# Transformer block: delta-rule mixer, window attention, product-key experts, gated embedding

A Trainium2 kernel in Tile, and a series of changes to it. Each change is traced through the code, then its result is given.

`project` normalizes the input and multiplies it by the weights, each float32 value split into a high and a low `F32R` part, and stores the projections in DRAM tiles. `mix` runs `deltanet` and `swa` per 128-row block, and `retrieve` finds 16 experts per token and head. Blocks in `ABLK` gather their expert rows by indirect DMA in a Python generator, `job`, while blocks in `BBLK` go through `dense`, which runs all experts with a gate matrix `gd`. `final` adds the gated embedding and the last norm. No semaphore is written by hand: each tile takes one of its tag's slots at its first write, and the framework derives all waits from the tiles' accesses.

## The inputs

The reference program's inputs, by name, type and shape:

~~~text
x: float32 [1, 1024, 1024]
p: float32 [1, 1, 1024, 256]
positions: int32 [1, 1024]
mix_norm: float32 [1, 1024]
w_in: float32 [1, 1024, 2824]
conv_w: float32 [1, 4, 1536]
dn_dt_bias: float32 [1, 4]
dn_a_log: float32 [1, 4]
dn_out_norm: float32 [1, 128]
attn_sinks: float32 [1, 8]
w_out: float32 [1, 1024, 1024]
ffn_norm: float32 [1, 1024]
peer_wq: float32 [1, 1024, 2048]
peer_keys: float32 [1, 8, 2, 128, 128]
peer_u: float32 [1, 16384, 1024]
peer_v: float32 [1, 16384, 1024]
ple_norm: float32 [1, 1024]
ple_gate: float32 [1, 1024, 1024]
ple_proj: float32 [1, 256, 1024]
final_norm: float32 [1024]
~~~

## The kernel

This version passes the check below.

~~~python
from contextlib import ExitStack
import concourse.bass as bass
import concourse.tile as tile
from concourse import mybir
from concourse._compat import with_exitstack
F32 = mybir.dt.float32
F32R = mybir.dt.float32r
BF = mybir.dt.bfloat16
I32 = mybir.dt.int32
U32 = mybir.dt.uint32
AF = mybir.ActivationFunctionType
ALU = mybir.AluOpType
AX = mybir.AxisListType.X
PSUM = bass.MemoryType.PSUM
DRAM = bass.MemoryType.DRAM
P = 128
T = 1024
NBLK = 8
D = 1024
DK = 8
NE = 128
EPS = 1e-6
NEG = -3.0e38
GROUPS = [[0, 1], [2, 3], [4, 5], [6, 7]]
ABLK = [0, 6, 7]
BBLK = [1, 2, 3, 4, 5]
NA = len(ABLK)
GC = 4
TB = 32
GBUF = 3
GPRE = 256
CONSTS = ["ident", "ui", "sl", "ones", "iota", "mp"] + [f"bm{l}" for l in range(7)]
def _consts():
    import numpy as np
    r = np.arange(P)
    parts = [np.eye(P), r[:, None] <= r[None, :], r[:, None] > r[None, :], np.ones((P, P)),
             np.broadcast_to(r[None, :], (P, P)), r[None, :] > r[:, None]]
    for l in range(7):
        s = 1 << l
        same = (r[:, None] // (2 * s)) == (r[None, :] // (2 * s))
        parts.append(same & (r[:, None] % (2 * s) >= s) & (r[None, :] % (2 * s) < s))
    sel = np.zeros((P, 8 + 50 + 16 + 16 + 16))
    sel[:, :8] = (500000.0 ** (-np.arange(0, 16, 2) / 16)).astype(np.float32)
    widths = [16 // (a + 1) for a in range(16)]
    starts = np.concatenate([[0], np.cumsum(widths)[:-1]])
    sel[:, 58:74] = starts
    sel[:, 74:90] = np.concatenate([[0], np.diff(starts)])
    sel[:, 90:106] = np.arange(16)
    return np.concatenate([np.concatenate(parts, axis=1), sel], axis=1).astype(np.float32)
@with_exitstack
def block_kernel(ctx: ExitStack, tc, I, out, dbg=None):
    nc = tc.nc
    V, S, G, PE = nc.vector, nc.scalar, nc.gpsimd, nc.tensor
    NB = NBLK - NA
    NT = NB * P
    def copy(o, i, **k):
        return S.activation(o, i, AF.Copy, **k)
    def tt(o, a, b, op):
        return V.tensor_tensor(o, a, b, op)
    def stt(o, a, s, b, op0, op1, **k):
        return V.scalar_tensor_tensor(o, a, s, b, op0, op1, **k)
    def bc(ap, axis, n):
        u = ap.unsqueeze(axis)
        shape = list(u.shape)
        shape[axis] = n
        return u.to_broadcast(shape)
    cp = ctx.enter_context(tc.tile_pool(name="cp", bufs=1))
    dr = ctx.enter_context(tc.tile_pool(name="dr", bufs=1, space=DRAM))
    gp = ctx.enter_context(tc.tile_pool(name="gp", bufs=GBUF))
    banks = {}
    def psum(es, **tags):
        banks.clear()
        pool = es.enter_context(tc.tile_pool(name="ps" + "".join(tags), bufs=1, space=PSUM))
        for t, n in tags.items():
            banks[t] = (pool, n)
    def bank(tag, shape=None):
        pool, n = banks[tag]
        t = pool.tile([P, 512], F32, tag=tag, name="bk_" + tag, bufs=n)
        if shape is None:
            return t
        n = 1
        for s in shape:
            n *= s
        v = t[:, :n]
        if len(shape) == 2:
            v = v.rearrange("p (a b) -> p a b", a=shape[0])
        return v
    cst = cp.tile([P, I["consts"].shape[1]], F32, name="cst")
    nc.sync.dma_start(cst, I["consts"])
    C = {n: cst[:, i * P:(i + 1) * P] for i, n in enumerate(CONSTS)}
    sel = cst[:, len(CONSTS) * P:]
    sel_b = cp.tile([P, 48], BF, name="sel_b")
    nc.vector.tensor_copy(sel_b, sel[:, 58:106])
    ident, UI, SL, ones, iota = (C[n] for n in ("ident", "ui", "sl", "ones", "iota"))
    def mm(o, l, r, start=True, stop=True):
        PE.matmul(o, l, r, start=start, stop=stop)
    def tr(o, i):
        PE.transpose(o, i, ident)
    def mm3(o, lh, ll, rh, rl, first, last):
        mm(o, lh, rh, first, False)
        mm(o, lh, rl, False, False)
        mm(o, ll, rh, False, last)
    x1d = dr.tile([NBLK, P, D], F32, name="x1d")
    h2d = dr.tile([max(NA, 1), P, D], F32, name="h2d")
    h2Td = [dr.tile([P, DK, NT], F32, name=f"h2Td{i}") for i in range(2)]
    gd = dr.tile([NT // TB, P, NE, TB], F32, name="gd")
    eidx = cp.tile([P, max(NA, 1), P], I32, name="eidx")
    gate_a = cp.tile([P, max(NA, 1), P], F32, name="gate_a")
    def rsqrt(pool, dst, src, scale, n):
        v = pool.tile([P, n], F32, tag=f"rsv{n}", name="rs_v")
        i = pool.tile([P, n], I32, tag=f"rsi{n}", name="rs_i")
        t = pool.tile([P, n], F32, tag=f"rst{n}", name="rs_t")
        V.tensor_scalar(v, src, scale, EPS, op0=ALU.mult, op1=ALU.add)
        V.tensor_scalar(i, v.bitcast(I32), 1, None, op0=ALU.logical_shift_right)
        V.tensor_scalar(i, i, -1.0, 1597463007.0, op0=ALU.mult, op1=ALU.add)
        y = i.bitcast(F32)
        for it in range(3):
            tt(t, y, y, ALU.mult)
            stt(t, t, -0.5, v, ALU.mult, ALU.mult)
            stt(dst if it == 2 else y, t, 1.5, y, ALU.add, ALU.mult)
    def transpose_split(tag, src, hi, lo, cols):
        for j in range(2):
            pt = bank(tag, [4, P])
            for i in range(4):
                tr(pt[:, i, :], src[:, (4 * j + i) * P:(4 * j + i + 1) * P])
            copy(hi[:, 4 * j:4 * j + 4, cols], pt)
            tt(lo[:, 4 * j:4 * j + 4, cols], pt, hi[:, 4 * j:4 * j + 4, cols], ALU.subtract)
    def split(raw, hi, lo):
        copy(hi, raw)
        tt(lo, raw, hi, ALU.subtract)
    qkvn = dr.tile([NBLK, P, 12, P], F32, name="qkvn")
    zcn = dr.tile([NBLK, P, 1280], F32, name="zcn")
    gall = cp.tile([P, NBLK, 4], F32, name="gall")
    ball = cp.tile([P, NBLK, 4], F32, name="ball")
    egall = cp.tile([P, 3, NBLK, 4], F32, name="egall")
    cos = cp.tile([P, NBLK, 8], F32, name="cos")
    sin = cp.tile([P, NBLK, 8], F32, name="sin")
    woc = [dr.tile([8, P, 4, 256], F32, name=f"woc{i}") for i in range(2)]
    wqc = [dr.tile([16, P, DK, P], F32, name=f"wqc{i}") for i in range(2)]
    wgc = [dr.tile([DK, P, D], F32, name=f"wgc{i}") for i in range(2)]
    prd = dr.tile([NBLK, P, D], F32, name="prd")
    def row(pool, key, n):
        t = pool.tile([P, n], F32, name=key)
        nc.sync.dma_start(t, I[key].partition_broadcast(P))
        return t
    def norm(pool, tag, xt, w, bufs):
        h = pool.tile([P, D], F32, tag=tag, name="h", bufs=bufs)
        ss = pool.tile([P, 1], F32, tag=tag + "ss", name="ss")
        S.activation(h, xt, AF.Square, accum_out=ss)
        rs = pool.tile([P, 1], F32, tag=tag + "rs", name="rs")
        rsqrt(pool, rs, ss, 1.0 / D, 1)
        stt(h, xt, rs, w, ALU.mult, ALU.mult)
        return h
    def project():
        with ExitStack() as es:
            c1 = es.enter_context(tc.tile_pool(name="c1", bufs=1))
            wp = es.enter_context(tc.tile_pool(name="wp", bufs=4))
            sm = es.enter_context(tc.tile_pool(name="sm", bufs=2))
            psum(es, acc=4, tp=4)
            def weights(src, shape):
                hi = wp.tile(shape, F32R, tag="whi", name="whi")
                lo = wp.tile(shape, F32R, tag="wlo", name="wlo")
                raw = wp.tile(shape, F32, tag="wraw", name="wraw")
                nc.sync.dma_start(raw, src)
                split(raw, hi, lo)
                return hi, lo
            mixw = row(c1, "mix_norm", D)
            hTh = c1.tile([P, DK, T], F32R, name="hTh")
            hTl = c1.tile([P, DK, T], F32R, name="hTl")
            for b in range(NBLK):
                xt = sm.tile([P, D], F32, tag="xt", name="xt", bufs=3)
                nc.sync.dma_start(xt, I["x"][b * P:(b + 1) * P, :])
                transpose_split("tp", norm(sm, "h", xt, mixw, 2), hTh, hTl, slice(b * P, (b + 1) * P))
            convw = c1.tile([P, 12, 4], F32, name="convw")
            nc.sync.dma_start(convw, I["convw"])
            onorm = row(c1, "out_norm", P)
            V.tensor_scalar(onorm, onorm, 0.5, None, op0=ALU.mult)
            dtb = row(c1, "dt_bias", 4)
            nea = row(c1, "a_log", 4)
            S.activation(nea, nea, AF.Exp)
            V.tensor_scalar(nea, nea, -1.0, None, op0=ALU.mult)
            def cached(src, shape, dst):
                hi, lo = weights(src, shape)
                G.dma_start(dst[0], hi.bitcast(F32))
                G.dma_start(dst[1], lo.bitcast(F32))
            def cached_tile(i):
                if i < 8:
                    ti, dh = i // 2, i % 2
                    cached(I["wo"][4 * dh:4 * dh + 4, :, ti * 256:(ti + 1) * 256].rearrange("k p c -> p k c"),
                           [P, 4, 256], [w[i] for w in woc])
                elif i < 24:
                    cached(I["wq"][i - 8], [P, DK, P], [w[i - 8] for w in wqc])
                else:
                    cached(I["wg"][i - 24], [P, D], [w[i - 24] for w in wgc])
            def projected():
                wps = [weights(I["wp"][k], [P, D]) for k in range(2)]
                pts = [weights(I["pT"][k], [P, T]) for k in range(2)]
                for b in range(NBLK):
                    pr = sm.tile([P, D], F32, tag="craw", name="pr")
                    for j in range(2):
                        pp_ = bank("acc")
                        cs = slice(j * 512, (j + 1) * 512)
                        for k in range(2):
                            ts_ = slice(b * P, (b + 1) * P)
                            mm3(pp_, pts[k][0][:, ts_], pts[k][1][:, ts_], wps[k][0][:, cs], wps[k][1][:, cs],
                                k == 0, k == 1)
                        copy(pr[:, cs], pp_, scale=0.5)
                    G.dma_start(prd[b], pr)
            for ct in range(12):
                wh, wl = weights(I["wc"][ct], [P, DK, P])
                if ct >= 1:
                    for i in range((ct - 1) * 32 // 11, ct * 32 // 11):
                        cached_tile(i)
                raw = sm.tile([P, 3 + T], F32, tag="craw", name="craw")
                V.memset(raw[:, :3], 0.0)
                for n in range(2):
                    pc = bank("acc")
                    cs = slice(n * 512, (n + 1) * 512)
                    for dk in range(DK):
                        mm3(pc, wh[:, dk], wl[:, dk], hTh[:, dk, cs], hTl[:, dk, cs], dk == 0, dk == DK - 1)
                    copy(raw[:, 3 + n * 512:3 + (n + 1) * 512], pc)
                acc = sm.tile([P, T], F32, tag="cacc", name="cacc")
                copy(acc, raw[:, 3:], scale=convw[:, ct, 3:4])
                for j in (2, 1, 0):
                    stt(acc, raw[:, j:j + T], convw[:, ct, j:j + 1], acc, ALU.mult, ALU.add)
                th = raw[:, 3:]
                S.activation(th, acc, AF.Tanh, scale=0.5)
                stt(acc, th, 1.0, acc, ALU.add, ALU.mult)
                qs = sm.tile([P, NBLK, P], F32, tag="cst", name="cst")
                for n in range(2):
                    pt = bank("tp", [4, P])
                    for i in range(4):
                        b = 4 * n + i
                        tr(pt[:, i, :], acc[:, b * P:(b + 1) * P])
                    copy(qs[:, 4 * n:4 * n + 4], pt)
                G.dma_start(qkvn[:, :, ct, :].rearrange("b p c -> p b c"), qs)
            ba = c1.tile([P, NBLK, 8], F32, name="ba")
            for ti in range(5):
                w = 264 if ti == 4 else 256
                c0 = ti * 256
                whs = [weights(I["wr"][4 * dh:4 * dh + 4, :, c0:c0 + w].rearrange("k p c -> p k c"), [P, 4, w])
                       for dh in range(2)]
                for b in range(NBLK):
                    pc = bank("acc", [w])
                    bs_ = slice(b * P, (b + 1) * P)
                    for dk in range(DK):
                        wh, wl = whs[dk // 4]
                        mm3(pc, hTh[:, dk, bs_], hTl[:, dk, bs_], wh[:, dk % 4], wl[:, dk % 4],
                            dk == 0, dk == DK - 1)
                    zt = sm.tile([P, 256], F32, tag="zt", name="zt", bufs=4)
                    if ti < 2:
                        S.activation(zt, pc, AF.Tanh, scale=0.5)
                        stt(zt, zt, 1.0, pc, ALU.add, ALU.mult)
                        zv = zt.rearrange("p (a b) -> p a b", b=P)
                        tt(zv, zv, bc(onorm, 1, 2), ALU.mult)
                    else:
                        copy(zt, pc[:, :256])
                    if ti == 4:
                        copy(ba[:, b, :], pc[:, 256:264])
                    G.dma_start(zcn[b, :, c0:c0 + 256], zt)
            S.activation(ball, ba[:, :, 0:4], AF.Exp, scale=-1.0)
            V.tensor_scalar(ball, ball, 1.0, None, op0=ALU.add)
            V.reciprocal(ball, ball)
            av = c1.tile([P, NBLK, 4], F32, name="av")
            tt(av, ba[:, :, 4:8], bc(dtb, 1, NBLK), ALU.add)
            stt(gall, av, -1.0, av, ALU.mult, ALU.max)
            S.activation(gall, gall, AF.Exp, scale=-1.0)
            V.tensor_scalar(gall, gall, 1.0, None, op0=ALU.add)
            S.activation(gall, gall, AF.Ln)
            stt(gall, av, 0.0, gall, ALU.max, ALU.add)
            tt(gall, gall, bc(nea, 1, NBLK), ALU.mult)
            pe = bank("acc", [3, NBLK * 4])
            gf = gall.rearrange("p a b -> p (a b)")
            mm(pe[:, 0], UI, gf)
            mm(pe[:, 1], SL, gf)
            mm(pe[:, 2], ones, gf)
            S.activation(egall.rearrange("p a b c -> p a (b c)"), pe, AF.Exp)
            rope_tables(sm, cos, sin)
            projected()
    def mix():
        with ExitStack() as es:
            c2 = es.enter_context(tc.tile_pool(name="c2", bufs=1))
            bg = es.enter_context(tc.tile_pool(name="bg", bufs=1))
            wp = es.enter_context(tc.tile_pool(name="wp2", bufs=4))
            sm = es.enter_context(tc.tile_pool(name="sm2", bufs=2))
            dn = es.enter_context(tc.tile_pool(name="dn", bufs=1))
            psum(es, dn=2, sw=2, s3=2, gm=2)
            ffnw = row(c2, "ffn_norm", D)
            sink = row(c2, "sinks", 8)
            state = {}
            dn_state = [c2.tile([P, 4, P], F32, name=f"dnS{i}") for i in range(2)]
            V.memset(dn_state[0], 0.0)
            def weights(src, shape):
                hi = wp.tile(shape, F32R, tag="whi", name="whi")
                lo = wp.tile(shape, F32R, tag="wlo", name="wlo")
                nc.sync.dma_start(hi.bitcast(F32), src[0])
                nc.sync.dma_start(lo.bitcast(F32), src[1])
                return hi, lo
            def pair(name, n):
                t = bg.tile([P, 2, DK, n], F32R, tag=name, name=name)
                return t[:, 0], t[:, 1]
            mts = {}
            def mixers(gi):
                grp = GROUPS[gi]
                mTh, mTl = mts[gi] = pair("mT", len(grp) * P)
                for bi, b in enumerate(grp):
                    cols = slice(bi * P, (bi + 1) * P)
                    deltanet(sm, dn, dn_state, b, qkvn[b], zcn[b], gall[:, b], ball[:, b],
                             egall[:, :, b], mTh, mTl, cols)
                    swa(sm, dn, state, b, zcn[b], cos, sin, sink, mTh, mTl, cols)
            def retrieve(gi):
                grp = GROUPS[gi]
                nb = len(grp)
                N = nb * P
                mTh, mTl = mts[gi]
                xts = []
                for bi, b in enumerate(grp):
                    xt = sm.tile([P, D], F32, tag="xt", name="x1")
                    nc.sync.dma_start(xt, I["x"][b * P:(b + 1) * P, :])
                    xts.append(xt)
                for ti in range(4):
                    cs = slice(ti * 256, (ti + 1) * 256)
                    pcs = [bank("s3", [256]) for _ in range(nb)]
                    for dh in range(4):
                        wh, wl = weights([w[ti * 2 + dh // 2][:, 2 * (dh % 2):2 * (dh % 2) + 2] for w in woc],
                                         [P, 2, 256])
                        for bi in range(nb):
                            bs_ = slice(bi * P, (bi + 1) * P)
                            for k in range(2):
                                dk = 2 * dh + k
                                mm3(pcs[bi], mTh[:, dk, bs_], mTl[:, dk, bs_], wh[:, k], wl[:, k],
                                    dk == 0, dk == DK - 1)
                    for bi in range(nb):
                        tt(xts[bi][:, cs], pcs[bi], xts[bi][:, cs], ALU.add)
                h2h, h2l = pair("h2", N)
                for bi, b in enumerate(grp):
                    xt = xts[bi]
                    bs_ = slice(bi * P, (bi + 1) * P)
                    G.dma_start(x1d[b], xt)
                    h = norm(sm, "h", xt, ffnw, 1)
                    if b in ABLK:
                        G.dma_start(h2d[ABLK.index(b)], h)
                    transpose_split("s3", h, h2h, h2l, bs_)
                    if b in BBLK:
                        t0 = (b - BBLK[0]) * P
                        G.dma_start(h2Td[0][:, :, t0:t0 + P], h2h.bitcast(F32)[:, :, bs_])
                        G.dma_start(h2Td[1][:, :, t0:t0 + P], h2l.bitcast(F32)[:, :, bs_])
                tv = [sm.tile([P, 16, 16], F32, tag="tv", name="tv") for _ in grp]
                tiu = [sm.tile([P, 16, 16], U32, tag="tiu", name="tiu") for _ in grp]
                for q4 in range(4):
                    qT = []
                    keysT = sm.tile([P, 4, P], F32, tag="keysT", name="keysT", bufs=1)
                    nc.sync.dma_start(keysT, I["keysT"][:, 4 * q4:4 * q4 + 4])
                    for q in range(4 * q4, 4 * q4 + 4):
                        whs = [weights([w[q][:, 4 * dh:4 * dh + 4] for w in wqc], [P, 4, P]) for dh in range(2)]
                        pq = bank("s3", [N])
                        for dk in range(DK):
                            wh, wl = whs[dk // 4]
                            mm3(pq, wh[:, dk % 4], wl[:, dk % 4], h2h[:, dk], h2l[:, dk], dk == 0, dk == DK - 1)
                        qt = sm.tile([P, N], F32, tag="qt", name="qt", bufs=5)
                        copy(qt, pq)
                        qT.append(qt)
                    for bi in range(nb):
                        pk = bank("s3", [4, P])
                        for i in range(4):
                            mm(pk[:, i], qT[i][:, bi * P:(bi + 1) * P], keysT[:, i])
                        sc = sm.tile([P, 4, P], F32, tag="sc", name="sc", bufs=2)
                        copy(sc, pk)
                        for i in range(4):
                            first_topk(dn, sc[:, i], tv[bi][:, 4 * q4 + i], tiu[bi][:, 4 * q4 + i])
                for bi, b in enumerate(grp):
                    topk(sm, dn, bg, b, tv[bi], tiu[bi])
            mixers(0)
            for gi in range(len(GROUPS)):
                if gi + 1 < len(GROUPS):
                    mixers(gi + 1)
                retrieve(gi)
            for _ in range(GPRE):
                next(job, None)
    def rope_tables(pool, cos, sin):
        n = NBLK * 8
        pi = pool.tile([P, NBLK], I32, name="pos_i", bufs=1)
        nc.sync.dma_start(pi, I["pos"])
        pf = pool.tile([P, NBLK], F32, name="pos_f", bufs=1)
        V.tensor_copy(pf, pi)
        f = lambda nm: pool.tile([P, NBLK, 8], F32, tag=nm, name=nm, bufs=1)
        r, k, kl, t = f("rp_r"), f("rp_k"), f("rp_kl"), f("rp_t")
        kh = pool.tile([P, NBLK, 8], F32R, name="rp_kh", bufs=1)
        ki = pool.tile([P, NBLK, 8], I32, name="rp_ki", bufs=1)
        tt(r, bc(pf, 2, 8), bc(sel[:, 0:8], 1, NBLK), ALU.mult)
        import math
        two_pi = 2 * math.pi
        from fractions import Fraction
        parts = []
        exact = Fraction(3141592653589793238462643383279502884197, 10 ** 39) * 2
        left = exact
        for i in range(5):
            e = 0
            v = left
            while v >= 2:
                v /= 2
                e += 1
            while v < 1:
                v *= 2
                e -= 1
            q = Fraction(int(v * 2048), 2048) * (Fraction(2) ** e)
            parts.append(float(q))
            left -= q
        V.tensor_scalar(k, r, 1.0 / two_pi, None, op0=ALU.mult)
        V.tensor_copy(ki, k)
        V.tensor_copy(k, ki)
        V.tensor_copy(kh, k)
        tt(kl, k, kh, ALU.subtract)
        for c in parts:
            stt(r, kh.bitcast(F32), -c, r, ALU.mult, ALU.add)
            stt(r, kl, -c, r, ALU.mult, ALU.add)
        V.tensor_scalar(k, r, 1.0 / two_pi, 12582912.0, op0=ALU.mult, op1=ALU.add)
        V.tensor_scalar(k, k, -12582912.0, None, op0=ALU.add)
        for c in parts[:4]:
            stt(r, k, -c, r, ALU.mult, ALU.add)
        lim = 3.1415925
        V.tensor_scalar(t, r, lim, -lim, op0=ALU.min, op1=ALU.max)
        S.activation(sin, t, AF.Sin)
        V.tensor_scalar(r, r, math.pi / 2, None, op0=ALU.add)
        V.tensor_scalar(k, r, math.pi, None, op0=ALU.is_gt)
        for c in parts[:3]:
            stt(r, k, -c, r, ALU.mult, ALU.add)
        V.tensor_scalar(t, r, lim, -lim, op0=ALU.min, op1=ALU.max)
        S.activation(cos, t, AF.Sin)
    def deltanet(sm, dn, dn_state, b, qkv_d, zc_d, g, beta, eg, mTh, mTl, cols):
        def t4(tag, bufs=1):
            return dn.tile([P, 4, P], F32, tag=tag, name=tag, bufs=bufs)
        qkv = dn.tile([P, 12, P], F32, tag="qkv", name="qkv")
        nc.sync.dma_start(qkv, qkv_d)
        zs = t4("zs")
        nc.sync.dma_start(zs.rearrange("p a b -> p (a b)"), zc_d[:, 0:512])
        sq = dn.tile([P, 8], F32, tag="sq", name="sq", bufs=2)
        junk = dn.tile([P, P], F32, tag="junk", name="junk", bufs=1)
        for i in range(8):
            S.activation(junk, qkv[:, i], AF.Square, accum_out=sq[:, i:i + 1])
        rq = dn.tile([P, 8], F32, tag="rq", name="rq", bufs=2)
        rsqrt(dn, rq, sq, 0.25, 8)
        V.tensor_scalar(rq[:, 0:4], rq[:, 0:4], 0.5 * float(P) ** -0.5, None, op0=ALU.mult)
        V.tensor_scalar(rq[:, 4:8], rq[:, 4:8], 0.5, None, op0=ALU.mult)
        cf = dn.tile([P, 4, 4], F32, tag="cf", name="cf", bufs=2)
        tt(cf[:, 0], rq[:, 0:4], eg[:, 0], ALU.mult)
        tt(cf[:, 1], rq[:, 4:8], eg[:, 1], ALU.mult)
        tt(cf[:, 2], rq[:, 4:8], eg[:, 0], ALU.mult)
        tt(cf[:, 2], cf[:, 2], beta, ALU.mult)
        V.tensor_scalar(cf[:, 3], beta, 0.5, None, op0=ALU.mult)
        def scaled(tag, base, col, bufs=1):
            t = t4(tag, bufs)
            for h in range(4):
                copy(t[:, h], qkv[:, base + h], scale=col[:, h:h + 1])
            return t
        def transposed(src, tag, bufs=1):
            p_ = bank("dn", [4, P])
            for h in range(4):
                tr(p_[:, h], src[:, h])
            t = t4(tag, bufs)
            copy(t, p_)
            return t
        kn = scaled("nat", 4, rq[:, 4:8], 2)
        kT = transposed(kn, "kT")
        qn = scaled("nat", 0, rq[:, 0:4], 2)
        qT = transposed(qn, "qT")
        qg = scaled("nat", 0, cf[:, 0], 2)
        qgT = transposed(qg, "qgT")
        kd = scaled("kd", 4, cf[:, 1])
        kb = scaled("kb", 4, cf[:, 2])
        vb = scaled("vb", 8, cf[:, 3])
        slg = t4("B", 2)
        tt(slg, bc(SL, 1, 4), bc(g, 2, P), ALU.mult)
        pd = bank("dn", [4, P])
        for h in range(4):
            mm(pd[:, h], UI, slg[:, h])
        A = t4("A")
        S.activation(A, pd, AF.Exp)
        pdt = bank("dn", [4, P])
        for h in range(4):
            mm(pdt[:, h], slg[:, h], UI)
        aq = t4("aq")
        S.activation(aq, pdt, AF.Exp)
        tt(aq, aq, bc(UI, 1, 4), ALU.mult)
        pkk = bank("dn", [4, P])
        for h in range(4):
            mm(pkk[:, h], kT[:, h], kT[:, h])
        for h in range(4):
            stt(A[:, h], pkk[:, h], beta[:, h:h + 1], A[:, h], ALU.mult, ALU.mult)
        pqk = bank("dn", [4, P])
        for h in range(4):
            mm(pqk[:, h], kT[:, h], qT[:, h])
        tt(aq, pqk, aq, ALU.mult)
        B = t4("B", 2)
        tt(B, A, bc(C["bm0"], 1, 4), ALU.mult)
        pbt = bank("dn", [4, P])
        for h in range(4):
            tr(pbt[:, h], B[:, h])
        X = t4("X")
        Y = t4("Y", 2)
        tt(X, bc(ident, 1, 4), B, ALU.subtract)
        tt(Y, bc(ident, 1, 4), pbt, ALU.subtract)
        for l in range(1, 7):
            B = t4("B", 2)
            tt(B, A, bc(C[f"bm{l}"], 1, 4), ALU.mult)
            pq = bank("dn", [4, P])
            for h in range(4):
                mm(pq[:, h], B[:, h], Y[:, h])
            Q = t4("kT")
            copy(Q, pq)
            py = bank("dn", [4, P])
            for h in range(4):
                mm(py[:, h], X[:, h], Q[:, h])
            Yn = t4("Y", 2)
            tt(Yn, Y, py, ALU.subtract)
            if l < 6:
                px = bank("dn", [4, P])
                for h in range(4):
                    tr(px[:, h], Yn[:, h])
                X = t4("X")
                copy(X, px)
            Y = Yn
        pw = bank("dn", [4, P])
        for h in range(4):
            mm(pw[:, h], kb[:, h], Y[:, h])
        nw = t4("qT")
        copy(nw, pw, scale=-1.0)
        S0, S1 = dn_state[b % 2], dn_state[(b + 1) % 2]
        pv = bank("dn", [4, P])
        for h in range(4):
            mm(pv[:, h], Y[:, h], vb[:, h], True, False)
            mm(pv[:, h], nw[:, h], S0[:, h], False, True)
        vn = t4("nat", 2)
        copy(vn, pv)
        pS = bank("dn", [4, P])
        for h in range(4):
            mm(pS[:, h], kd[:, h], vn[:, h])
        for h in range(4):
            stt(S1[:, h], S0[:, h], eg[:, 2, h:h + 1], pS[:, h], ALU.mult, ALU.add)
        po = bank("dn", [4, P])
        for h in range(4):
            mm(po[:, h], qgT[:, h], S0[:, h], True, False)
            mm(po[:, h], aq[:, h], vn[:, h], False, True)
        so = dn.tile([P, 4], F32, tag="so", name="so", bufs=2)
        for h in range(4):
            S.activation(junk, po[:, h], AF.Square, accum_out=so[:, h:h + 1])
        ro = dn.tile([P, 4], F32, tag="ro", name="ro", bufs=2)
        rsqrt(dn, ro, so, 1.0 / P, 4)
        for h in range(4):
            stt(zs[:, h], po[:, h], ro[:, h:h + 1], zs[:, h], ALU.mult, ALU.mult)
        pt = bank("dn", [4, P])
        for h in range(4):
            tr(pt[:, h], zs[:, h])
        copy(mTh[:, 0:4, cols], pt)
        tt(mTl[:, 0:4, cols], pt, mTh[:, 0:4, cols], ALU.subtract)
    def swa(sm, dn, state, b, zc_d, cos, sin, sink, mTh, mTl, cols):
        qk = dn.tile([P, 12, 64], F32, tag="qk", name="qk", bufs=1)
        nc.sync.dma_start(qk.rearrange("p a b -> p (a b)"), zc_d[:, 512:1280])
        x1, x2 = qk[:, 0:10, 0:8], qk[:, 0:10, 8:16]
        cb, sb = bc(cos[:, b], 1, 10), bc(sin[:, b], 1, 10)
        r = dn.tile([P, 4, 10, 8], F32, tag="rope", name="rope")
        tt(r[:, 0], x1, cb, ALU.mult)
        tt(r[:, 1], x2, sb, ALU.mult)
        tt(r[:, 2], x2, cb, ALU.mult)
        tt(r[:, 3], x1, sb, ALU.mult)
        tt(x1, r[:, 0], r[:, 1], ALU.subtract)
        tt(x2, r[:, 2], r[:, 3], ALU.add)
        pt = bank("sw", [4, P])
        for j in range(4):
            tr(pt[:, j], qk[:, 2 * j:2 * j + 2].rearrange("p a b -> p (a b)"))
        qT = dn.tile([P, 4, P], F32, tag="sqT", name="sqT")
        copy(qT, pt)
        pk = bank("sw", [P])
        tr(pk, qk[:, 8:10].rearrange("p a b -> p (a b)"))
        kz = dn.tile([P, 2, P], F32, tag="kz", name="kz", bufs=3)
        vz = dn.tile([P, 2, P], F32, tag="vz", name="vz", bufs=3)
        G.memset(kz, 0.0)
        G.memset(vz, 0.0)
        copy(kz[0:64, 0], pk[0:64])
        copy(kz[64:128, 1], pk[64:128])
        for kv in range(2):
            G.tensor_copy(vz[:, kv, 64 * kv:64 * kv + 64], qk[:, 10 + kv])
        prev = state.get("kv")
        s = dn.tile([P, 8, P], F32, tag="s", name="s")
        for j in range(4):
            p_ = bank("sw")
            pv = p_.rearrange("p (w k t) -> p w k t", w=2, k=2)
            for kv in range(2):
                mm(pv[:, 0, kv], qT[:, j], kz[:, kv])
                if prev is not None:
                    mm(pv[:, 1, kv], qT[:, j], prev[0][:, kv])
            sj = s[:, 2 * j:2 * j + 2]
            copy(sj, pv[:, 0])
            if prev is not None:
                V.copy_predicated(sj, bc(MP.bitcast(U32), 1, 2), pv[:, 1])
            else:
                V.copy_predicated(sj, bc(MP.bitcast(U32), 1, 2), bc(negt, 1, 2).to_broadcast([P, 2, P]))
        mx = dn.tile([P, 8], F32, tag="mx", name="mx", bufs=2)
        V.tensor_reduce(mx, s, AX, ALU.max)
        nm = dn.tile([P, 8], F32, tag="nm", name="nm", bufs=2)
        stt(nm, mx, 0.125, sink, ALU.mult, ALU.max)
        es = dn.tile([P, 8], F32, tag="es", name="es", bufs=2)
        tt(es, sink, nm, ALU.subtract)
        S.activation(es, es, AF.Exp)
        V.tensor_scalar(nm, nm, -1.0, None, op0=ALU.mult)
        den = dn.tile([P, 8], F32, tag="den", name="den", bufs=2)
        for h in range(8):
            S.activation(s[:, h], s[:, h], AF.Exp, bias=nm[:, h:h + 1], scale=0.125, accum_out=den[:, h:h + 1])
        tt(den, den, es, ALU.add)
        V.reciprocal(den, den)
        tt(s, s, bc(den, 2, P), ALU.mult)
        po = bank("sw", [4, P])
        pof = po.rearrange("p a b -> p (a b)")
        for kv in range(2):
            pa = bank("sw", [4, P])
            for j in range(4):
                tr(pa[:, j], s[:, 2 * j + kv])
            ac = dn.tile([P, 4, P], F32, tag="ac", name="ac", bufs=2)
            tt(ac, pa, bc(UI, 1, 4), ALU.mult)
            mm(pof, vz[:, kv], ac.rearrange("p a b -> p (a b)"), kv == 0, prev is None and kv == 1)
            if prev is not None:
                ap_ = dn.tile([P, 4, P], F32, tag="ac", name="ap", bufs=2)
                tt(ap_, pa, bc(SL, 1, 4), ALU.mult)
                mm(pof, prev[1][:, kv], ap_.rearrange("p a b -> p (a b)"), False, kv == 1)
        copy(mTh[:, 4:8, cols], po)
        tt(mTl[:, 4:8, cols], po, mTh[:, 4:8, cols], ALU.subtract)
        state["kv"] = (kz, vz)
    MP = C["mp"]
    negt = cp.tile([P, 1], F32, name="negt")
    V.memset(negt, NEG)
    def first_topk(dn, sc, v, iu):
        V.max(out=v[:, 0:8], in_=sc)
        V.max_index(out=iu[:, 0:8], in_max=v[:, 0:8], in_values=sc)
        r = dn.tile([P, P], F32, tag="tkr", name="tkr", bufs=2)
        V.match_replace(out=r, in_to_replace=v[:, 0:8], in_values=sc, imm_value=NEG)
        V.max(out=v[:, 8:16], in_=r)
        V.max_index(out=iu[:, 8:16], in_max=v[:, 8:16], in_values=r)
    def topk(sm, dn, bg, b, v, iu):
        ix = dn.tile([P, 8, 2, 16], BF, tag="tix", name="tix")
        V.tensor_copy(ix.rearrange("p h t k -> p (h t) k"), iu)
        vv = v.rearrange("p (h t) k -> p h t k", t=2)
        cand = dn.tile([P, 8, 50], F32, tag="cand", name="cand")
        o = 0
        for a in range(8):
            w = 16 // (a + 1)
            tt(cand[:, :, o:o + w], vv[:, :, 0, a:a + 1].to_broadcast([P, 8, w]), vv[:, :, 1, 0:w], ALU.add)
            o += w
        tt(cand[:, :, o:o + 8], vv[:, :, 0, 8:16], vv[:, :, 1, 0:1].to_broadcast([P, 8, 8]), ALU.add)
        bs = dn.tile([P, 8, 16], F32, tag="bs", name="bs")
        pu = dn.tile([P, 8, 16], U32, tag="pu", name="pu")
        for h in range(8):
            c = cand[:, h]
            V.max(out=bs[:, h, 0:8], in_=c)
            V.max_index(out=pu[:, h, 0:8], in_max=bs[:, h, 0:8], in_values=c)
            V.match_replace(out=c, in_to_replace=bs[:, h, 0:8], in_values=c, imm_value=NEG)
            V.max(out=bs[:, h, 8:16], in_=c)
            V.max_index(out=pu[:, h, 8:16], in_max=bs[:, h, 8:16], in_values=c)
        pos = dn.tile([P, P], BF, tag="pos", name="pos")
        V.tensor_copy(pos, pu.rearrange("p a b -> p (a b)"))
        dx = dn.tile([P, 8, 16], BF, tag="dx", name="dx")
        V.tensor_copy(dx[:, :, 0:1], ix[:, :, 0, 0:1])
        tt(dx[:, :, 1:16], ix[:, :, 0, 1:16], ix[:, :, 0, 0:15], ALU.subtract)
        i1 = dn.tile([P, P], F32, tag="i1", name="i1")
        i2 = dn.tile([P, P], F32, tag="i2", name="i2")
        for hh in range(2):
            big = sm.tile([P, 2, 64, 16], BF, tag="get3", name="get3", bufs=1)
            ge, t3 = big[:, 0], big[:, 1]
            ks = slice(64 * hh, 64 * hh + 64)
            ps_ = pos[:, ks]
            def summed(dst, x):
                tt(x[:, :, 0:8], x[:, :, 0:8], x[:, :, 8:16], ALU.add)
                tt(x[:, :, 0:4], x[:, :, 0:4], x[:, :, 4:8], ALU.add)
                tt(x[:, :, 0:2], x[:, :, 0:2], x[:, :, 2:4], ALU.add)
                tt(dst, x[:, :, 0], x[:, :, 1], ALU.add)
            def by_head(x):
                return x.rearrange("p (h k) a -> p h k a", h=4)
            tt(ge, bc(ps_, 2, 16), bc(sel_b[:, 0:16], 1, 64), ALU.is_ge)
            tt(by_head(t3), by_head(ge), bc(dx[:, 4 * hh:4 * hh + 4], 2, 16), ALU.mult)
            summed(i1[:, ks], t3)
            tt(t3, ge, bc(sel_b[:, 16:32], 1, 64), ALU.mult)
            st = dn.tile([P, 64], BF, tag="st", name="st")
            summed(st, t3)
            tt(st, ps_, st, ALU.subtract)
            tt(ge, bc(st, 2, 16), bc(sel_b[:, 32:48], 1, 64), ALU.is_equal)
            tt(by_head(t3), by_head(ge), bc(ix[:, 4 * hh:4 * hh + 4, 1], 2, 16), ALU.mult)
            summed(i2[:, ks], t3)
        ga = gate_a[:, ABLK.index(b)] if b in ABLK else dn.tile([P, P], F32, tag="ga", name="ga")
        gv = ga.rearrange("p (h k) -> p h k", k=16)
        tt(gv, bs, bs[:, :, 0:1].to_broadcast([P, 8, 16]), ALU.subtract)
        S.activation(gv, gv, AF.Exp)
        gs = dn.tile([P, 8], F32, tag="gs", name="gs")
        V.tensor_reduce(gs, gv, AX, ALU.add)
        V.reciprocal(gs, gs)
        tt(gv, gv, bc(gs, 2, 16), ALU.mult)
        if b in ABLK:
            stt(eidx[:, ABLK.index(b)], i1, 128.0, i2, ALU.mult, ALU.add)
            return
        pt = bank("gm", [4, P])
        tr(pt[:, 0], i1)
        tr(pt[:, 1], i2)
        tr(pt[:, 2], ga)
        tT = dn.tile([P, 3, P], F32, tag="tT", name="tT")
        copy(tT, pt[:, 0:3])
        NTK = 4
        for tb in range(P // TB):
            stage = bg.tile([P, NE, TB], F32, tag="stage", name="stage")
            for t8 in range(TB // NTK):
                c0 = tb * TB + t8 * NTK
                o1 = dn.tile([P, NTK, P], F32, tag="o1", name="o1", bufs=2)
                o2 = dn.tile([P, NTK, P], F32, tag="o2", name="o2", bufs=2)
                tt(o1, bc(iota, 1, NTK), bc(tT[:, 0, c0:c0 + NTK], 2, P), ALU.is_equal)
                tt(o2, bc(iota, 1, NTK), bc(tT[:, 1, c0:c0 + NTK], 2, P), ALU.is_equal)
                for i in range(NTK):
                    copy(o2[:, i], o2[:, i], scale=tT[:, 2, c0 + i:c0 + i + 1])
                for q in range(NTK // 4):
                    pg = bank("gm", [4, P])
                    for i in range(4):
                        mm(pg[:, i], o2[:, 4 * q + i], o1[:, 4 * q + i])
                    t0 = t8 * NTK + 4 * q
                    copy(stage[:, :, t0:t0 + 4].rearrange("p e t -> p t e"), pg)
            G.dma_start(gd[(b - BBLK[0]) * (P // TB) + tb], stage)
    def gather_block(a):
        b = ABLK[a]
        h2n = gp.tile([P, D], F32, tag="hacc", name="h2n", bufs=1)
        nc.sync.dma_start(h2n, h2d[a])
        dots = gp.tile([P, P], F32, tag="dots", name="dots", bufs=1)
        def rows(tab, s):
            r = gp.tile([P, D], F32, tag="rows", name="rows")
            G.indirect_dma_start(out=r, out_offset=None, in_=tab,
                                 in_offset=bass.IndirectOffsetOnAxis(ap=eidx[:, a, s:s + 1], axis=0))
            return r
        for s in range(P):
            u = rows(I["u"], s)
            V.tensor_tensor_reduce(out=u, in0=u, in1=h2n, op0=ALU.mult, op1=ALU.add, scale=1.0, scalar=0.0,
                                   accum_out=dots[:, s:s + 1])
            yield
        w = dots
        S.activation(w, dots, AF.Gelu_apprx_tanh)
        tt(w, w, gate_a[:, a], ALU.mult)
        acc = gp.tile([P, D], F32, tag="hacc", name="acc", bufs=1)
        nc.sync.dma_start(acc, x1d[b])
        for s in range(P):
            v = rows(I["v"], s)
            stt(acc, v, w[:, s:s + 1], acc, ALU.mult, ALU.add)
            yield
        nc.sync.dma_start(x1d[b], acc)
    def gather_job():
        for a in range(NA):
            yield from gather_block(a)
    def dense(xB):
        with ExitStack() as es:
            pp = es.enter_context(tc.tile_pool(name="pp", bufs=1))
            up = es.enter_context(tc.tile_pool(name="up", bufs=2))
            vp = es.enter_context(tc.tile_pool(name="vp", bufs=2))
            psum(es, u=4, y=4)
            hT = [pp.tile([P, DK, NT], F32R, name=f"hT{i}") for i in range(2)]
            for i in range(2):
                nc.sync.dma_start(hT[i].bitcast(F32), h2Td[i])
            nc.sync.dma_start(xB, x1d[BBLK[0]:BBLK[0] + NB].rearrange("b p d -> p b d"))
            nparts = (NT + 511) // 512
            step = (NT // nparts + TB - 1) // TB * TB
            parts = [(n0, min(step, NT - n0)) for n0 in range(0, NT, step)]
            total = NA * 2 * P - GPRE
            done = 0
            for cg in range(NE // GC):
                Gt = vp.tile([P, NT // TB, GC, TB], F32, tag="Gt", name="Gt", bufs=1)
                nc.sync.dma_start(Gt.rearrange("p t g k -> p t (g k)"),
                                  gd[:, :, cg * GC:(cg + 1) * GC, :].rearrange("t p g k -> p t (g k)"))
                vs, ws = [], []
                for ci in range(GC):
                    c = cg * GC + ci
                    ur = up.tile([P, DK, P], F32, tag="ur", name="ur")
                    nc.sync.dma_start(ur, I["uT"][c])
                    uh = up.tile([P, DK, P], F32R, tag="uh", name="uh")
                    ul = up.tile([P, DK, P], F32R, tag="ul", name="ul")
                    split(ur, uh, ul)
                    vr = vp.tile([P, D], F32, tag="vr", name="vr")
                    nc.sync.dma_start(vr, I["v"][c * P:(c + 1) * P, :])
                    vh = vp.tile([P, D], F32R, tag="vh", name="vh", bufs=GC + 1)
                    vl = vp.tile([P, D], F32R, tag="vl", name="vl", bufs=GC + 1)
                    split(vr, vh, vl)
                    vs.append((vh, vl))
                    wh = vp.tile([P, NT], F32R, tag="wh", name="wh", bufs=GC + 1)
                    wl = vp.tile([P, NT], F32R, tag="wl", name="wl", bufs=GC + 1)
                    for n0, n in parts:
                        pa = bank("u", [n])
                        for dk in range(DK):
                            mm3(pa, uh[:, dk], ul[:, dk], hT[0][:, dk, n0:n0 + n], hT[1][:, dk, n0:n0 + n],
                                dk == 0, dk == DK - 1)
                        ge = vp.tile([P, n], F32, tag="ge", name="ge")
                        S.activation(ge, pa, AF.Gelu_apprx_tanh)
                        g3 = ge.rearrange("p (t k) -> p t k", k=TB)
                        tt(g3, g3, Gt[:, n0 // TB:(n0 + n) // TB, ci, :], ALU.mult)
                        copy(wh[:, n0:n0 + n], ge)
                        tt(wl[:, n0:n0 + n], ge, wh[:, n0:n0 + n], ALU.subtract)
                    ws.append((wh, wl))
                    want = total * (c + 1) // NE
                    while done < want and next(job, "end") != "end":
                        done += 1
                for bi in range(NB):
                    for j in range(2):
                        cs = slice(j * 512, (j + 1) * 512)
                        py = bank("y")
                        for ci in range(GC):
                            (vh, vl), (wh, wl) = vs[ci], ws[ci]
                            ts_ = slice(bi * P, (bi + 1) * P)
                            mm3(py, wh[:, ts_], wl[:, ts_], vh[:, cs], vl[:, cs], ci == 0, ci == GC - 1)
                        tt(xB[:, bi, cs], py, xB[:, bi, cs], ALU.add)
            for _ in job:
                pass
    def final(xB):
        with ExitStack() as es:
            cf = es.enter_context(tc.tile_pool(name="fc", bufs=1))
            wg = [cf.tile([P, DK, D], F32R, name=f"wg{i}") for i in range(2)]
            fp = es.enter_context(tc.tile_pool(name="fp", bufs=2))
            psum(es, g=4, tp=4)
            for i in range(2):
                for k in range(DK):
                    nc.sync.dma_start(wg[i][:, k].bitcast(F32), wgc[i][k])
            plew = row(cf, "ple_norm", D)
            finw = row(cf, "final_norm", D)
            for b in ABLK + BBLK:
                if b in ABLK:
                    xt = fp.tile([P, D], F32, tag="xt", name="xt")
                    nc.sync.dma_start(xt, x1d[b])
                else:
                    xt = xB[:, b - BBLK[0]]
                pr = fp.tile([P, D], F32, tag="pr", name="pr")
                nc.sync.dma_start(pr, prd[b])
                h = norm(fp, "h", xt, plew, 2)
                hh = fp.tile([P, DK, P], F32R, tag="hh", name="hh")
                hl = fp.tile([P, DK, P], F32R, tag="hl", name="hl")
                transpose_split("tp", h, hh, hl, slice(0, P))
                for j in range(2):
                    cs = slice(j * 512, (j + 1) * 512)
                    pg = bank("g")
                    for dk in range(DK):
                        mm3(pg, hh[:, dk], hl[:, dk], wg[0][:, dk, cs], wg[1][:, dk, cs],
                            dk == 0, dk == DK - 1)
                    gt = fp.tile([P, 512], F32, tag="gt", name="gt")
                    S.activation(gt, pg, AF.Tanh, scale=0.5)
                    stt(gt, gt, 1.0, pr[:, cs], ALU.add, ALU.mult)
                    tt(xt[:, cs], gt, xt[:, cs], ALU.add)
                o = norm(fp, "h", xt, finw, 2)
                nc.sync.dma_start(out[b * P:(b + 1) * P, :], o)
    project()
    job = gather_job()
    mix()
    with tc.tile_pool(name="xB", bufs=1) as xp:
        xB = xp.tile([P, NB, D], F32, name="xB")
        dense(xB)
        final(xB)
def _host(inputs):
    import numpy as np
    c = np.ascontiguousarray
    a = {k: np.asarray(v) for k, v in inputs.items()}
    w = a["w_in"][0]
    wq4 = w[:, 2056:2568].reshape(1024, 2, 4, 64).transpose(0, 2, 1, 3).reshape(1024, 512)
    rest = np.concatenate([w[:, 1536:2048], wq4, w[:, 2568:2696], w[:, 2696:2824], w[:, 2048:2056]], axis=1)
    wo = a["w_out"][0]
    wo_s = wo[512:].reshape(2, 4, 64, 1024).transpose(1, 0, 2, 3).reshape(512, 1024)
    d = {
        "consts": _consts(),
        "x": a["x"][0],
        "pos": a["positions"][0].reshape(8, 128).T,
        "mix_norm": a["mix_norm"][0],
        "wc": w[:, :1536].reshape(8, 128, 12, 128).transpose(2, 1, 0, 3),
        "wr": rest.reshape(8, 128, 1288),
        "convw": a["conv_w"][0].reshape(4, 12, 128).transpose(2, 1, 0),
        "dt_bias": a["dn_dt_bias"][0],
        "a_log": a["dn_a_log"][0],
        "out_norm": a["dn_out_norm"][0],
        "sinks": a["attn_sinks"][0].reshape(2, 4).T.reshape(8),
        "wo": np.concatenate([wo[:512], wo_s], axis=0).reshape(8, 128, 1024),
        "ffn_norm": a["ffn_norm"][0],
        "wq": a["peer_wq"][0].reshape(8, 128, 16, 128).transpose(2, 1, 0, 3),
        "keysT": a["peer_keys"][0].reshape(16, 128, 128).transpose(2, 0, 1),
        "uT": a["peer_u"][0].reshape(128, 128, 8, 128).transpose(0, 3, 2, 1),
        "u": a["peer_u"][0],
        "v": a["peer_v"][0],
        "ple_norm": a["ple_norm"][0],
        "wg": a["ple_gate"][0].reshape(8, 128, 1024),
        "wp": a["ple_proj"][0].reshape(2, 128, 1024),
        "pT": a["p"][0, 0].T.reshape(2, 128, 1024),
        "final_norm": a["final_norm"],
    }
    return {k: c(v) for k, v in d.items()}
def build(arrays):
    import concourse.bacc as bacc
    nc = bacc.Bacc("TRN2", target_bir_lowering=False, num_devices=1)
    ins = {k: nc.dram_tensor(f"in_{k}_dram", v.shape, mybir.dt.from_np(v.dtype), kind="ExternalInput").ap()
           for k, v in arrays.items()}
    out = nc.dram_tensor("out_0_dram", (T, D), F32, kind="ExternalOutput").ap()
    with tile.TileContext(nc) as tc:
        block_kernel(tc, ins, out)
    return nc
def kernel(**inputs):
    from concourse.bass_utils import run_bass_kernel_spmd
    arrays = _host(inputs)
    nc = build(arrays)
    r = run_bass_kernel_spmd(nc, [{f"in_{k}_dram": v for k, v in arrays.items()}], core_ids=[0])
    return r.results[0]["out_0_dram"].reshape(1, T, D)
~~~

## The check

Each version is built for the chip and then run in the instruction-level simulator with its race detector on. The run must end, and the outputs must be finite and agree with the reference within bounds. A version can fail by a data race (a PSUM bank conflict among them), a semaphore race, a deadlock, NaN or inf, wrong values, a read of memory that it has not written, or a refusal by the build. The simulator fills memory that was never written with NaN and refuses most reads of bytes that still belong to an earlier tile. Tile gives a tile its slot at its first write; tiles of one tag take their slots in the order in which the code first writes them, while other ready work may be reordered; a deadlock over slots is found when the kernel is built.

## Change 1, to the kernel above

~~~diff
--- before.py
+++ after.py
@@ -22,13 +22,12 @@
 EPS = 1e-6
 NEG = -3.0e38
 GROUPS = [[0, 1], [2, 3], [4, 5], [6, 7]]
-ABLK = [0, 6, 7]
-BBLK = [1, 2, 3, 4, 5]
+ABLK = [5, 6, 7]
+BBLK = [0, 1, 2, 3, 4]
 NA = len(ABLK)
 GC = 4
 TB = 32
-GBUF = 3
-GPRE = 256
+GBUF = 4
 CONSTS = ["ident", "ui", "sl", "ones", "iota", "mp"] + [f"bm{l}" for l in range(7)]
 def _consts():
     import numpy as np
@@ -66,11 +65,10 @@
         return u.to_broadcast(shape)
     cp = ctx.enter_context(tc.tile_pool(name="cp", bufs=1))
     dr = ctx.enter_context(tc.tile_pool(name="dr", bufs=1, space=DRAM))
-    gp = ctx.enter_context(tc.tile_pool(name="gp", bufs=GBUF))
     banks = {}
     def psum(es, **tags):
         banks.clear()
-        pool = es.enter_context(tc.tile_pool(name="ps" + "".join(tags), bufs=1, space=PSUM))
+        pool = es.enter_context(tc.tile_pool(name="ps" + "".join(tags), bufs=1, space=PSUM, reuse_waits="tile"))
         for t, n in tags.items():
             banks[t] = (pool, n)
     def bank(tag, shape=None):
@@ -279,11 +277,12 @@
             projected()
     def mix():
         with ExitStack() as es:
-            c2 = es.enter_context(tc.tile_pool(name="c2", bufs=1))
-            bg = es.enter_context(tc.tile_pool(name="bg", bufs=1))
-            wp = es.enter_context(tc.tile_pool(name="wp2", bufs=4))
-            sm = es.enter_context(tc.tile_pool(name="sm2", bufs=2))
-            dn = es.enter_context(tc.tile_pool(name="dn", bufs=1))
+            c2 = es.enter_context(tc.tile_pool(name="c2", bufs=1, reuse_waits="tile"))
+            wp = es.enter_context(tc.tile_pool(name="wp2", bufs=4, side="right", reuse_waits="tile"))
+            sm = es.enter_context(tc.tile_pool(name="sm2", bufs=2, side="right", reuse_waits="tile"))
+            hp = es.enter_context(tc.tile_pool(name="hp", bufs=1, side="right", reuse_waits="tile"))
+            dn = es.enter_context(tc.tile_pool(name="dn", bufs=1, reuse_waits="tile"))
+            bg = es.enter_context(tc.tile_pool(name="bg", bufs=1, reuse_waits="tile"))
             psum(es, dn=2, sw=2, s3=2, gm=2)
             ffnw = row(c2, "ffn_norm", D)
             sink = row(c2, "sinks", 8)
@@ -297,7 +296,7 @@
                 nc.sync.dma_start(lo.bitcast(F32), src[1])
                 return hi, lo
             def pair(name, n):
-                t = bg.tile([P, 2, DK, n], F32R, tag=name, name=name)
+                t = (hp if name == "h2" else bg).tile([P, 2, DK, n], F32R, tag=name, name=name)
                 return t[:, 0], t[:, 1]
             mts = {}
             def mixers(gi):
@@ -375,8 +374,6 @@
                 if gi + 1 < len(GROUPS):
                     mixers(gi + 1)
                 retrieve(gi)
-            for _ in range(GPRE):
-                next(job, None)
     def rope_tables(pool, cos, sin):
         n = NBLK * 8
         pi = pool.tile([P, NBLK], I32, name="pos_i", bufs=1)
@@ -719,7 +716,7 @@
                     t0 = t8 * NTK + 4 * q
                     copy(stage[:, :, t0:t0 + 4].rearrange("p e t -> p t e"), pg)
             G.dma_start(gd[(b - BBLK[0]) * (P // TB) + tb], stage)
-    def gather_block(a):
+    def gather_block(gp, a):
         b = ABLK[a]
         h2n = gp.tile([P, D], F32, tag="hacc", name="h2n", bufs=1)
         nc.sync.dma_start(h2n, h2d[a])
@@ -744,14 +741,15 @@
             stt(acc, v, w[:, s:s + 1], acc, ALU.mult, ALU.add)
             yield
         nc.sync.dma_start(x1d[b], acc)
-    def gather_job():
+    def gather_job(gp):
         for a in range(NA):
-            yield from gather_block(a)
+            yield from gather_block(gp, a)
     def dense(xB):
         with ExitStack() as es:
-            pp = es.enter_context(tc.tile_pool(name="pp", bufs=1))
-            up = es.enter_context(tc.tile_pool(name="up", bufs=2))
-            vp = es.enter_context(tc.tile_pool(name="vp", bufs=2))
+            pp = es.enter_context(tc.tile_pool(name="pp", bufs=1, reuse_waits="tile"))
+            up = es.enter_context(tc.tile_pool(name="up", bufs=2, reuse_waits="tile"))
+            gp = es.enter_context(tc.tile_pool(name="gp", bufs=GBUF, side="right"))
+            vp = es.enter_context(tc.tile_pool(name="vp", bufs=2, side="right", reuse_waits="tile"))
             psum(es, u=4, y=4)
             hT = [pp.tile([P, DK, NT], F32R, name=f"hT{i}") for i in range(2)]
             for i in range(2):
@@ -760,7 +758,8 @@
             nparts = (NT + 511) // 512
             step = (NT // nparts + TB - 1) // TB * TB
             parts = [(n0, min(step, NT - n0)) for n0 in range(0, NT, step)]
-            total = NA * 2 * P - GPRE
+            total = NA * 2 * P
+            job = gather_job(gp)
             done = 0
             for cg in range(NE // GC):
                 Gt = vp.tile([P, NT // TB, GC, TB], F32, tag="Gt", name="Gt", bufs=1)
@@ -810,9 +809,9 @@
                 pass
     def final(xB):
         with ExitStack() as es:
-            cf = es.enter_context(tc.tile_pool(name="fc", bufs=1))
+            cf = es.enter_context(tc.tile_pool(name="fc", bufs=1, reuse_waits="tile"))
             wg = [cf.tile([P, DK, D], F32R, name=f"wg{i}") for i in range(2)]
-            fp = es.enter_context(tc.tile_pool(name="fp", bufs=2))
+            fp = es.enter_context(tc.tile_pool(name="fp", bufs=2, reuse_waits="tile"))
             psum(es, g=4, tp=4)
             for i in range(2):
                 for k in range(DK):
@@ -844,9 +843,8 @@
                 o = norm(fp, "h", xt, finw, 2)
                 nc.sync.dma_start(out[b * P:(b + 1) * P, :], o)
     project()
-    job = gather_job()
     mix()
-    with tc.tile_pool(name="xB", bufs=1) as xp:
+    with tc.tile_pool(name="xB", bufs=1, reuse_waits="tile") as xp:
         xB = xp.tile([P, NB, D], F32, name="xB")
         dense(xB)
         final(xB)
@@ -891,7 +889,7 @@
     ins = {k: nc.dram_tensor(f"in_{k}_dram", v.shape, mybir.dt.from_np(v.dtype), kind="ExternalInput").ap()
            for k, v in arrays.items()}
     out = nc.dram_tensor("out_0_dram", (T, D), F32, kind="ExternalOutput").ap()
-    with tile.TileContext(nc) as tc:
+    with tile.TileContext(nc, schedule_with_timeline_sim=True) as tc:
         block_kernel(tc, ins, out)
     return nc
 def kernel(**inputs):
~~~

The change makes blocks 5 to 7 the gathered ones, moves `gp` and the whole gather job into `dense`, splits pools over two sides with `reuse_waits="tile"`, and schedules with the timeline simulation. Two things are to be checked: whether every tile placed on bytes of a closed pool waits for that pool's last accesses, and whether `gd`, `h2Td`, `x1d` and `xB` index the same blocks under the new `BBLK`.

`project`, `mix` and `dense` each leave their `ExitStack` before the next phase opens pools, so later tiles land on bytes of closed pools. Every on-chip access, DMAs included, names a tile; no line builds an address. A tile's release depends on every instruction that accessed it, and where `reuse_waits="tile"` is set it makes, by its name, the tile the unit of that wait. `gp` keeps the default, with which the pools of the kernel above pass on their bytes. The PSUM pools fill eight banks in each phase and pass them on likewise. The moved job stays within `gp`: `want` takes 6 steps per chunk, 768 = 3 × 256 in all, and `for _ in job` issues the last store of `acc` before `gp` closes.

`BBLK` runs without gaps from 0. `gd[(b - BBLK[0]) * (P // TB) + tb]` covers entries 0 to 19 of 20, and the `h2Td` columns cover 0 to 639 of 640. `dense` loads `x1d[0:5]` into `xB`, and `final` reads it at `b - BBLK[0]`. Blocks 5 to 7 use `ABLK.index(b)`, 0 to 2, in `h2d`, `eidx` and `gate_a`. The two lists cover all eight blocks once.

Verdict: it passes the check.

Result: the version passed the check.

## Change 2, on top of change 1

~~~diff
--- before.py
+++ after.py
@@ -320,13 +320,12 @@
                 for ti in range(4):
                     cs = slice(ti * 256, (ti + 1) * 256)
                     pcs = [bank("s3", [256]) for _ in range(nb)]
-                    for dh in range(4):
-                        wh, wl = weights([w[ti * 2 + dh // 2][:, 2 * (dh % 2):2 * (dh % 2) + 2] for w in woc],
-                                         [P, 2, 256])
+                    for dh in range(2):
+                        wh, wl = weights([w[ti * 2 + dh] for w in woc], [P, 4, 256])
                         for bi in range(nb):
                             bs_ = slice(bi * P, (bi + 1) * P)
-                            for k in range(2):
-                                dk = 2 * dh + k
+                            for k in range(4):
+                                dk = 4 * dh + k
                                 mm3(pcs[bi], mTh[:, dk, bs_], mTl[:, dk, bs_], wh[:, k], wl[:, k],
                                     dk == 0, dk == DK - 1)
                     for bi in range(nb):
@@ -348,14 +347,13 @@
                 tiu = [sm.tile([P, 16, 16], U32, tag="tiu", name="tiu") for _ in grp]
                 for q4 in range(4):
                     qT = []
-                    keysT = sm.tile([P, 4, P], F32, tag="keysT", name="keysT", bufs=1)
+                    keysT = sm.tile([P, 4, P], F32, tag="keysT", name="keysT")
                     nc.sync.dma_start(keysT, I["keysT"][:, 4 * q4:4 * q4 + 4])
                     for q in range(4 * q4, 4 * q4 + 4):
-                        whs = [weights([w[q][:, 4 * dh:4 * dh + 4] for w in wqc], [P, 4, P]) for dh in range(2)]
+                        wh, wl = weights([w[q] for w in wqc], [P, DK, P])
                         pq = bank("s3", [N])
                         for dk in range(DK):
-                            wh, wl = whs[dk // 4]
-                            mm3(pq, wh[:, dk % 4], wl[:, dk % 4], h2h[:, dk], h2l[:, dk], dk == 0, dk == DK - 1)
+                            mm3(pq, wh[:, dk], wl[:, dk], h2h[:, dk], h2l[:, dk], dk == 0, dk == DK - 1)
                         qt = sm.tile([P, N], F32, tag="qt", name="qt", bufs=5)
                         copy(qt, pq)
                         qT.append(qt)
~~~

The change loads `woc` and `wqc` weights in whole tiles, doubling the size of each `whi` and `wlo` slot, and gives `keysT` two buffers. Two things are to be checked: whether the enlarged `wp2` and `sm2` fit in SBUF beside `cp`, `c2`, `hp`, `dn` and `bg`, and whether each `wh[:, k]` and `wh[:, dk]` still meets the matching `dk` slice of `mTh` and `h2h`.

During `mix` the open SBUF pools are `cp`, `c2`, `wp2`, `sm2`, `hp`, `dn` and `bg`; `gp` opens only in `dense`. Padded to 32 B, they take per partition 11,456 B for `cp`, 8,224 B for `c2`, 16,384 B for `hp`, 77,088 B for `dn` and 32,768 B for `bg`. A weight tile is now 1,024 floats, 4,096 B, so two tags of four slots make `wp2` 32,768 B. The second `keysT` slot makes `sm2` 34,112 B. The sum is 212,800 B. The Trainium skill's SBUF page gives 224 KiB less 16 KiB of descriptor scratch, about 212,992 B, so the pools fit narrowly.

`cached_tile(i)` stores `dk` slices 4·`dh` to 4·`dh` + 3 of column block `ti` at `i` = 2·`ti` + `dh`. The loop loads `w[ti * 2 + dh]` and pairs `wh[:, k]` with `dk = 4 * dh + k`, so `dk` runs from 0 to 7 once, starting and stopping the sum there. `wqc[q]` holds all eight slices, so `wh[:, dk]` meets `h2h[:, dk]`.

Verdict: it passes the check.

Result: the version passed the check.

## Change 3, to the kernel above

~~~diff
--- before.py
+++ after.py
@@ -279,11 +279,12 @@
             projected()
     def mix():
         with ExitStack() as es:
-            c2 = es.enter_context(tc.tile_pool(name="c2", bufs=1))
-            bg = es.enter_context(tc.tile_pool(name="bg", bufs=1))
-            wp = es.enter_context(tc.tile_pool(name="wp2", bufs=4))
-            sm = es.enter_context(tc.tile_pool(name="sm2", bufs=2))
-            dn = es.enter_context(tc.tile_pool(name="dn", bufs=1))
+            c2 = es.enter_context(tc.tile_pool(name="c2", bufs=1, reuse_waits="tile"))
+            wp = es.enter_context(tc.tile_pool(name="wp2", bufs=4, side="right", reuse_waits="tile"))
+            sm = es.enter_context(tc.tile_pool(name="sm2", bufs=2, side="right", reuse_waits="tile"))
+            hp = es.enter_context(tc.tile_pool(name="hp", bufs=1, side="right", reuse_waits="tile"))
+            dn = es.enter_context(tc.tile_pool(name="dn", bufs=1, reuse_waits="tile"))
+            bg = es.enter_context(tc.tile_pool(name="bg", bufs=1, reuse_waits="tile"))
             psum(es, dn=2, sw=2, s3=2, gm=2)
             ffnw = row(c2, "ffn_norm", D)
             sink = row(c2, "sinks", 8)
@@ -297,7 +298,7 @@
                 nc.sync.dma_start(lo.bitcast(F32), src[1])
                 return hi, lo
             def pair(name, n):
-                t = bg.tile([P, 2, DK, n], F32R, tag=name, name=name)
+                t = (hp if name == "h2" else bg).tile([P, 2, DK, n], F32R, tag=name, name=name)
                 return t[:, 0], t[:, 1]
             mts = {}
             def mixers(gi):
@@ -364,7 +365,7 @@
                         pk = bank("s3", [4, P])
                         for i in range(4):
                             mm(pk[:, i], qT[i][:, bi * P:(bi + 1) * P], keysT[:, i])
-                        sc = sm.tile([P, 4, P], F32, tag="sc", name="sc", bufs=2)
+                        sc = sm.tile([P, 4, P], F32, tag="sc", name="sc", bufs=3)
                         copy(sc, pk)
                         for i in range(4):
                             first_topk(dn, sc[:, i], tv[bi][:, 4 * q4 + i], tiu[bi][:, 4 * q4 + i])
@@ -721,7 +722,7 @@
             G.dma_start(gd[(b - BBLK[0]) * (P // TB) + tb], stage)
     def gather_block(a):
         b = ABLK[a]
-        h2n = gp.tile([P, D], F32, tag="hacc", name="h2n", bufs=1)
+        h2n = gp.tile([P, D], F32, tag="h2n", name="h2n", bufs=1)
         nc.sync.dma_start(h2n, h2d[a])
         dots = gp.tile([P, P], F32, tag="dots", name="dots", bufs=1)
         def rows(tab, s):
@@ -734,10 +735,10 @@
             V.tensor_tensor_reduce(out=u, in0=u, in1=h2n, op0=ALU.mult, op1=ALU.add, scale=1.0, scalar=0.0,
                                    accum_out=dots[:, s:s + 1])
             yield
-        w = dots
+        w = gp.tile([P, P], F32, tag="wgt", name="wgt", bufs=1)
         S.activation(w, dots, AF.Gelu_apprx_tanh)
         tt(w, w, gate_a[:, a], ALU.mult)
-        acc = gp.tile([P, D], F32, tag="hacc", name="acc", bufs=1)
+        acc = gp.tile([P, D], F32, tag="acc", name="acc", bufs=1)
         nc.sync.dma_start(acc, x1d[b])
         for s in range(P):
             v = rows(I["v"], s)
~~~

The change splits the pools of `mix` over two sides with `reuse_waits="tile"`, adds `hp`, gives `sc` a third buffer, and gives `h2n`, `acc` and `w` tags of their own. Two things are to be checked: whether the enlarged `gp` and `sm2` fit in SBUF with every pool open during `mix`, and whether `mix` tiles wait for the last accesses to the `project` bytes they take over.

`gp` is opened at the top of `block_kernel` and stays open through `mix`. Its tiles are now `h2n` 4,096 B, `acc` 4,096 B, `dots` 512 B, `wgt` 512 B and three `rows` slots of 4,096 B: 21,504 B per partition. The third `sc` slot brings `sm2` to 34,112 B. With `cp` 11,456 B, `c2` 8,224 B, `wp2` 16,384 B, `hp` 16,384 B and `dn` 77,088 B, the pools placed ahead of `bg` hold 185,152 B. The Trainium skill's SBUF page leaves about 208 KiB, 212,992 B, after the descriptor scratch, so about 27 KiB remain.

`bg` is opened last and holds `mT`, 2 × 8 × 256 floats, and `stage`, 128 × 32 floats: 16,384 B each, 32,768 B together. Moving `h2` into `hp` only shifts its bytes, and both sides draw on the same partition. `bg` lacks about 5 KiB.

The tiles of `project` have releases that depend on all their accessors, so taking over their bytes would be ordered. It does not come to that, because `bg` cannot be placed.

Verdict: the build refuses it.

Result: the version was refused by the build.

~~~text
ValueError: Not enough space for pool "bg" with 32 kb per partition, max_allocated=0 in MemoryType.SB. There was 27.03125 kb per partition left
  Pool allocated at kernel.py:287
  line 901, in kernel: nc = build(arrays)
  line 896, in build: block_kernel(tc, ins, out)
~~~
